# A change to a kernel

A Trainium2 kernel in Tile. Each change is traced through the code before it is run; then its result is given, and at the end why.

## The inputs

From the reference program:

~~~python
D_MODEL = 1024
BATCH = 1
SEQ = 512
DEPTH = 1
MEM_LEN = 256
POOL_WINDOWS = (2, 4, 8, 16)
POOL_GROUPS = 4
POOL_GROUP_DIM = D_MODEL // 8
POOL_DIM = POOL_GROUPS * POOL_GROUP_DIM
MLA_HEADS = 8
QK_NOPE_DIM = 128
QK_ROPE_DIM = 64
V_HEAD_DIM = 128
Q_LORA_RANK = 384
KV_LORA_RANK = 256
MLA_V_DIM = MLA_HEADS * V_HEAD_DIM
ROPE_THETA = 10000.0
Q_BLOCK = 128
XATTN_HEADS = 4
XATTN_HEAD_DIM = 128
XATTN_DIM = XATTN_HEADS * XATTN_HEAD_DIM
N_BRANCHES = 3
IN_SPLIT_SIZES = (POOL_DIM, Q_LORA_RANK, KV_LORA_RANK, QK_ROPE_DIM, XATTN_DIM, N_BRANCHES * D_MODEL)
D_IN = sum(IN_SPLIT_SIZES)
N_GROUPS = 4
EXPERTS_PER_GROUP = 8
N_EXPERTS = N_GROUPS * EXPERTS_PER_GROUP
TOP_K = 2
D_EXPERT = D_MODEL // 4
MOE_BLOCK = 128
RMS_EPS = 1e-6
NEG_INF = -1e30
kernel_name = "hybrid_pool_mla_memxattn_hmoe"
~~~

The reference program's inputs, by name, type and shape:

~~~text
x: float32 [1, 512, 1024]
mem: float32 [1, 256, 1024]
positions: int32 [1, 512]
mix_norm_g: float32 [1, 1024]
w_in: float32 [1, 1024, 4800]
gate_b: float32 [1, 3, 1024]
q_norm_g: float32 [1, 384]
w_uq: float32 [1, 384, 1536]
kv_norm_g: float32 [1, 256]
w_uk: float32 [1, 256, 1024]
w_uv: float32 [1, 256, 1024]
pool_w: float32 [1, 4, 128, 128]
pool_scale: float32 [1, 512]
mem_norm_g: float32 [1, 1024]
w_mem_kv: float32 [1, 1024, 1024]
w_br_pool: float32 [1, 512, 1024]
w_br_mla: float32 [1, 1024, 1024]
w_br_mem: float32 [1, 512, 1024]
w_out: float32 [1, 1024, 1024]
ffn_norm_g: float32 [1, 1024]
w_router_group: float32 [1, 1024, 4]
b_router_group: float32 [1, 4]
w_router_expert: float32 [1, 1024, 32]
b_router_expert: float32 [1, 32]
w_gate_e: float32 [1, 32, 1024, 256]
w_up_e: float32 [1, 32, 1024, 256]
w_down_e: float32 [1, 32, 256, 1024]
final_norm_g: float32 [1024]
~~~

## The kernel

This version passes the check below. Parts that the changes do not touch are left out, as marked.

~~~python
from contextlib import ExitStack
import numpy as np
import concourse.bass as bass
import concourse.tile as tile
from concourse import mybir
from concourse._compat import with_exitstack
F32 = mybir.dt.float32
F32R = mybir.dt.float32r
BF16 = mybir.dt.bfloat16
I32 = mybir.dt.int32
AF = mybir.ActivationFunctionType
OP = mybir.AluOpType
AX = mybir.AxisListType.X
PSUM = bass.MemoryType.PSUM
DRAM = bass.MemoryType.DRAM
T = 512
D = 1024
MEM = 256
KD = 8
HEADS = 8
XHEADS = 4
WINDOWS = (2, 4, 8, 16)
NG = 4
EPG = 8
NE = 32
DE = 256
CAP = 64
EPS = 1e-6
BIG = 1024.0
NEG = -1e30
PE_PAIRS = 4
C_IDENT, C_ONES, C_IOTA1, C_TOKS, C_IO4, C_IO32 = 0, 128, 256, 384, 512, 516
C_TOKID, C_TILE, C_INVF, C_SGN, C_CNT, C_END = 548, 552, 556, 557, 558, 622
B_IDENT, B_ONES, B_MASK, B_TRI = 0, 128, 256, 384
P_MIX, P_MEM, P_Q, P_KV, P_PS, P_GB, P_FFN, P_END = 0, 8, 16, 19, 21, 25, 49, 57
@with_exitstack
def trunk_and_moe(ctx, tc, a, out):
    nc = tc.nc
    v, s, g, pe = nc.vector, nc.scalar, nc.gpsimd, nc.tensor
    def pool(name, **kw):
        return tc.tile_pool(name=name, bufs=1, reuse_waits="tile", **kw)
    opened = []
    class Scope:
        def __init__(self, name, **kw):
            self.cm = pool(name, **kw)
            self.p = self.cm.__enter__()
            opened.append(self)
        def close(self):
            self.cm.__exit__(None, None, None)
            opened.remove(self)
    cst = Scope("cst").p
    U = Scope("u").p
# ... lines 53 to 58 left out
    PA = PAs.p
    n = [0]
    def nm(b):
        n[0] += 1
        return f"{b}{n[0]}"
    def ut(dt=F32, shape=(128, 512)):
        return U.tile(list(shape), dt, tag="u", name=nm("u"), bufs=25)
    def gt(dt=F32, shape=(128, 512)):
        return G1.tile(list(shape), dt, tag="g", name=nm("g"), bufs=36)
    def mt(dt=F32, shape=(128, 512)):
        return G2.tile(list(shape), dt, tag="m", name=nm("m"), bufs=6)
    def rt(dt=F32, shape=(128, 1024)):
        return U.tile(list(shape), dt, tag="r", name=nm("r"), bufs=3)
    def bank(p, tag, bufs, shape=(128, 512)):
        return p.tile(list(shape), F32, tag=tag, name=nm(tag), bufs=bufs)
    def mmb():
        return bank(PA, "mm", 4)
    K = cst.tile([128, C_END], F32, name="K")
    PR = cst.tile([128, P_END], F32, name="PR")
    KB = cst.tile([128, 512], BF16, name="KB")
    ident = K[:, C_IDENT:C_IDENT + 128]
    ones = K[:, C_ONES:C_ONES + 128]
    eps = cst.tile([128, 1], F32, name="eps")
    wr = cst.tile([128, KD, 36], F32, name="wr")
    brb = cst.tile([128, 36], F32, name="brb")
    sync = nc.sync
    def sub_lo(lo, x, hi, eng):
        eng.tensor_tensor(lo, x, hi.bitcast(F32), op=OP.subtract)
    def split(hi, lo, x, eng=None, scale=None):
        if scale is None:
            s.copy(hi, x)
            sub_lo(lo, x, hi, eng or v)
        else:
            s.activation(hi, x, AF.Copy, scale=scale)
            v.scalar_tensor_tensor(lo, x, scale, hi.bitcast(F32), op0=OP.mult, op1=OP.subtract)
    def rsqrt(dst, ms, inv):
        s.activation(dst, ms, AF.Sqrt, bias=eps[:, 0:1], scale=inv)
        v.reciprocal(dst, dst)
    chunks = [("w_in", c, 1024) for c in range(6)]
    chunks += [("pool_w", None, 512)] + [("w_in", c, 1024) for c in range(6, 10)]
    chunks += [("w_mk", c, 1024) for c in range(4)] + [("w_mv", c, 1024) for c in range(4)]
    chunks += [("w_in", c, 1024) for c in range(10, 14)]
    chunks += [("w_in", 14 + b * 8 + d, 1024) for b in (1, 0, 2) for d in range(KD)]
    chunks += [("w_bpm", d, 1024) for d in range(KD)]
    chunks += [("w_r_", 0, 384), ("w_v", 0, 512), ("w_qk", 0, 640)]
    for h in range(HEADS):
        if h + 1 < HEADS:
            chunks.append(("w_qk", h + 1, 640))
        if h < 6:
            chunks.append(("w_v", (h + 1) // 2, 512) if h % 2 else ("w_r_", h // 2 + 1, 384))
    chunks += [("w_bl", d, 1024) for d in range(KD)] + [("w_o", d, 1024) for d in range(KD)]
    LD = 3
    class Stream:
        raw, done, at = {}, {}, 0
        nload = nsplit = 0
        def load(self, upto):
            while self.nload < min(upto, len(chunks)):
                name, i, cols = chunks[self.nload]
                r = rt()
                sync.dma_start(r[:, :cols], a[name] if i is None else a[name][i])
                self.raw[self.nload] = r
                self.nload += 1
        def split(self, upto):
            while self.nsplit < min(upto, len(chunks)):
                c = self.nsplit
                cols = chunks[c][2]
                r = self.raw.pop(c)
                hi = G2.tile([128, 1024], F32R, tag="wh", name=nm("wh"), bufs=3)
                lo = G2.tile([128, 1024], F32R, tag="wl", name=nm("wl"), bufs=3)
                s.copy(hi[:, :cols], r[:, :cols])
                sub_lo(lo[:, :cols], r[:, :cols], hi[:, :cols], v if c % 3 == 0 else g)
                self.done[c] = (hi, lo)
                self.nsplit += 1
        def use(self, name, i, ahead=1):
            c = self.at
            assert chunks[c][:2] == (name, i), (chunks[c], name, i)
            self.at += 1
            self.split(c + 1 + ahead)
            self.load(self.nsplit + LD)
            return self.done.pop(c)
    WS = Stream()
    def mm3(ps, terms, start=True, stop=True):
        m = len(terms)
        for i, (lh, ll, rh, rl) in enumerate(terms):
            pe.matmul(ps, lhsT=lh, rhs=rh, start=start and i == 0, stop=False)
            pe.matmul(ps, lhsT=lh, rhs=rl, start=False, stop=False)
        for i, (lh, ll, rh, rl) in enumerate(terms):
            pe.matmul(ps, lhsT=ll, rhs=rh, start=False, stop=stop and i == m - 1)
    def kterms(w, rhs, n=KD, base=0):
        return [(w[0][:, (base + k) * 128:(base + k + 1) * 128], w[1][:, (base + k) * 128:(base + k + 1) * 128], rhs[k][0], rhs[k][1])
                for k in range(n)]
    late = []
    def defer(n, f):
        late.append([n, f])
    def tick():
        for e in late:
            e[0] -= 1
        for e in [e for e in late if e[0] <= 0]:
            late.remove(e)
            e[1]()
    order = tc.manual_schedule()
    order.__enter__()
    sync.dma_start(PR, a["params"])
    g.memset(eps, EPS)
    xs, acc, acc2 = [], None, None
    sqs = []
    for k in range(KD):
        xr = mt()
        sync.dma_start(xr, a["xT"][:, k])
        if k == 0:
            WS.load(1)
# ... lines 170 to 172 left out
        gk = PR[:, P_MIX + k:P_MIX + k + 1]
        split(h, l, xr, scale=gk)
        if k == 0:
            WS.split(1)
        xs.append((h, l))
        sq = gt()
        if k % 2:
            s.activation(sq, xr, AF.Square)
            if acc is None:
                acc = sq
            else:
                v.tensor_tensor(acc, acc, sq, op=OP.add)
        else:
            g.tensor_tensor(sq, xr, xr, op=OP.mult)
            if acc2 is None:
                acc2 = sq
            else:
                sqs.append(sq)
    sync.dma_start(K, a["consts"])
    for sq in sqs:
        v.tensor_tensor(acc2, acc2, sq, op=OP.add)
    v.tensor_tensor(acc, acc, acc2, op=OP.add)
    rx = gt()
    def unit(name, i, rhs):
        w = WS.use(name, i)
        ps = mmb()
        mm3(ps, kterms(w, rhs))
        tick()
        return ps
    def inproj(c):
        return unit("w_in", c, xs)
    def scaled(ps, alloc, eng=None):
        z = alloc()
        v.tensor_tensor(z, ps, rx, op=OP.mult)
        return z
    def latent_start(pss):
        zs = [scaled(ps, gt) for ps in pss]
        sq = []
        for z in zs:
            q = mt()
            s.activation(q, z, AF.Square)
            sq.append(q)
        return zs, sq
    def latent_end(st, gcol, res):
        zs, sq = st
        ps = mmb()
        for i, q in enumerate(sq):
            pe.matmul(ps, lhsT=ones, rhs=q, start=i == 0, stop=i == len(sq) - 1)
        r = mt()
        rsqrt(r, ps, 1.0 / (128 * len(zs)))
        for i, z in enumerate(zs):
            v.scalar_tensor_tensor(z, z, PR[:, gcol + i:gcol + i + 1], r, op0=OP.mult, op1=OP.mult)
            h, l = gt(F32R), gt(F32R)
            split(h, l, z, g)
            res.append((h, l))
    p0 = inproj(0)
    p1 = inproj(1)
    ps = mmb()
    pe.matmul(ps, lhsT=ones, rhs=acc, start=True, stop=True)
    rsqrt(rx, ps, 1.0 / D)
    kb = mt()
    sync.dma_start(kb, a["consts_b"])
    s.copy(KB, kb)
    sync.dma_start(wr, a["w_r"])
    sync.dma_start(brb, a["b_r"].broadcast_to([128, 36]))
    ckv, cq = [], []
    p2 = inproj(2)
    lkv = latent_start((p0, p1))
    p3 = inproj(3)
    p4 = inproj(4)
    latent_end(lkv, P_KV, ckv)
    lq = latent_start((p2, p3, p4))
    pos = mt(I32)
    sync.dma_start(pos, a["positions"].broadcast_to([128, T]))
    ang = gt()
    v.tensor_copy(ang, pos)
    v.tensor_scalar(ang, ang, K[:, C_INVF:C_INVF + 1], None, op0=OP.mult)
    TWO_PI = 2.0 * np.pi
    c1 = 6.28125
    c2 = 2029.0 / 2 ** 20
    c3 = float(TWO_PI - c1 - c2)
    MAGIC = 12582912.0
    PI_LO = 3.1415925
    sgn = K[:, C_SGN:C_SGN + 1]
    tabs = []
    def table(quarter):
        t, m = gt(), mt()
        v.tensor_scalar(m, ang, 1.0 / TWO_PI, 0.25 * quarter, op0=OP.mult, op1=OP.add)
        v.tensor_scalar(m, m, MAGIC, -MAGIC, op0=OP.add, op1=OP.add)
        v.scalar_tensor_tensor(t, m, -c1, ang, op0=OP.mult, op1=OP.add)
        v.scalar_tensor_tensor(t, m, -c2, t, op0=OP.mult, op1=OP.add)
        v.scalar_tensor_tensor(t, m, -c3, t, op0=OP.mult, op1=OP.add)
        v.tensor_scalar(t, t, float(np.pi / 2) * quarter, PI_LO, op0=OP.add, op1=OP.min)
        v.tensor_scalar(t, t, -PI_LO, None, op0=OP.max)
        s.activation(t, t, AF.Sin)
        tabs.append(t)
    table(1)
    table(0)
    cos, sin = tabs
    v.tensor_scalar(sin, sin, sgn, None, op0=OP.mult)
    def rope_a(src):
        x, b = mt(), mt()
        for q in range(4):
            o = (q ^ 1) * 32
            s.copy(b[q * 32:(q + 1) * 32], src[o:o + 32])
        v.tensor_tensor(x, src, cos, op=OP.mult)
        g.tensor_tensor(b, b, sin, op=OP.mult)
        g.tensor_tensor(x, x, b, op=OP.add)
        return x
    p5 = inproj(5)
    latent_end(lq, P_Q, cq)
    kr = scaled(p5, mt)
    K2, kl = gt(F32R), gt(F32R)
    split(K2, kl, rope_a(kr))
    ms = []
    macc = [None]
    def mem_prep(k2):
        mr = mt(F32, (128, 2, MEM))
        sync.dma_start(mr, a["memT"][:, 2 * k2:2 * k2 + 2])
        h, l = ut(F32R, (128, 2, MEM)), ut(F32R, (128, 2, MEM))
        for j in range(2):
            split(h[:, j], l[:, j], mr[:, j], scale=PR[:, P_MEM + 2 * k2 + j:P_MEM + 2 * k2 + j + 1])
            ms.append((h[:, j], l[:, j]))
        sq = mt()
        s.activation(sq, mr.rearrange("p a b -> p (a b)"), AF.Square)
        if macc[0] is None:
            macc[0] = sq
        else:
            g.tensor_tensor(macc[0], macc[0], sq, op=OP.add)
    yp = [None] * 4
    pw = WS.use("pool_w", None)
    for gi, w in enumerate(WINDOWS):
        u = scaled(inproj(6 + gi), mt)
        cur = u
        d = 1
        while d < w:
            nx = mt()
            v.tensor_tensor(nx[:, d:], cur[:, d:], cur[:, :T - d], op=OP.add)
            g.tensor_copy(nx[:, :d], cur[:, :d])
            cur = nx
            d *= 2
        e = w - 1
        v.tensor_tensor(cur[:, :e], cur[:, :e], K[:, C_CNT + 16 * gi:C_CNT + 16 * gi + e], op=OP.mult)
        v.scalar_tensor_tensor(cur, cur, 1.0 / w, u, op0=OP.mult, op1=OP.subtract)
        h, l = mt(F32R), mt(F32R)
        split(h, l, cur, g)
        def mix(gi=gi, h=h, l=l):
            ps = mmb()
            sl = slice(gi * 128, (gi + 1) * 128)
            mm3(ps, [(pw[0][:, sl], pw[1][:, sl], h, l)])
            yh, yl = gt(F32R), gt(F32R)
            split(yh, yl, ps, scale=PR[:, P_PS + gi:P_PS + gi + 1])
            yp[gi] = (yh, yl)
        defer(1, mix)
        mem_prep(gi)
    g.tensor_tensor(macc[0][:, :MEM], macc[0][:, :MEM], macc[0][:, MEM:], op=OP.add)
    rm = gt()
    rmp = cst.tile([128, 2], F32, name="rmp")
    def mem_norm():
        st = mmb()
        pe.matmul(st[:, :MEM], lhsT=ones, rhs=macc[0][:, :MEM], start=True, stop=True)
        rsqrt(rm[:, :MEM], st[:, :MEM], 1.0 / D)
        st = mmb()
        for j in range(2):
            pe.matmul(st[:, j:j + 1], lhsT=macc[0][:, j * 128:(j + 1) * 128], rhs=ones[:, 0:1], start=True, stop=True)
        rsqrt(rmp, st[:, 0:2], 1.0 / D)
    km = []
    for h_ in range(XHEADS):
        w = WS.use("w_mk", h_)
        ps = mmb()
        mm3(ps[:, :MEM], kterms(w, ms))
        if h_ == 0:
            tick()
            mem_norm()
        t = mt()
        v.tensor_tensor(t[:, :MEM], ps[:, :MEM], rm[:, :MEM], op=OP.mult)
        kk = gt(F32R)
        split(kk[:, :MEM], kk[:, MEM:], t[:, :MEM])
        km.append(kk)
    vps = [mmb(), mmb()]
    for c in range(4):
        w = WS.use("w_mv", c)
        for j in range(2):
            js = slice(j * 128, (j + 1) * 128)
            mm3(vps[j], [(ms[2 * c + i][0][:, js], ms[2 * c + i][1][:, js], w[0][:, i * 512:(i + 1) * 512], w[1][:, i * 512:(i + 1) * 512])
                         for i in range(2)], start=c == 0, stop=c == 3)
    vm = []
    for j in range(2):
        h, l = gt(F32R), gt(F32R)
        split(h, l, vps[j], scale=rmp[:, j:j + 1])
        vm.append((h, l))
    xq = []
    for h_ in range(XHEADS):
        z = scaled(inproj(10 + h_), mt)
        h, l = ut(F32R), ut(F32R)
        split(h, l, z, scale=128.0 ** -0.5)
        xq.append((h, l))
    def softmax(S, w):
        st4 = cst.tile([128, 4], F32, tag="st4", name=nm("st4"), bufs=6)
        v.reduce_max(st4[:, 0:1], S[:, :w], axis=AX, negate=True)
        P = mt()
        s.activation(P[:, :w], S[:, :w], AF.Exp, bias=st4[:, 0:1], accum_out=st4[:, 1:2])
        def finish():
            v.reciprocal(st4[:, 2:3], st4[:, 1:2])
            g.tensor_scalar(P[:, :w], P[:, :w], st4[:, 2:3], 1.0, op0=OP.mult, op1=OP.mult)
        return P, finish
    def ptile():
        return G2.tile([128, 1664], F32R, tag="pt", name=nm("pt"), bufs=2)
    G1big = cst.tile([128, KD, T], F32, tag="acc", name="g1big", bufs=1)
    gates = [[None] * KD for _ in range(3)]
    gext = []
    def gate_alloc(b, d):
        if b == 1:
            return G1big[:, d]
        if b == 0 or d == 0:
            return ut()
        if d <= 5:
            return gt()
        if not gext:
            gext.append(ptile())
        return gext[0][:, (d - 6) * 512:(d - 5) * 512].bitcast(F32)
    sig = []
    def gate_units():
        for b in (1, 0, 2):
            for d in range(KD):
                w = WS.use("w_in", 14 + b * 8 + d)
                ps = mmb()
                tm = kterms(w, xs)
                for k, (lh, ll, rh, rl) in enumerate(tm):
# ... lines 402 to 407 left out
                t = gate_alloc(b, d)
                v.tensor_tensor(t, ps, rx, op=OP.mult)
                gates[b][d] = t
                c = P_GB + b * 8 + d
                f = (lambda t=t, c=c: s.activation(t, t, AF.Sigmoid, bias=PR[:, c:c + 1]))
                if sig is not None and mem_busy[0]:
                    sig.append(f)
                else:
                    f()
                yield
    mem_busy = [True]
    GU = gate_units()
    def fill():
        next(GU, None)
        tick()
    zero = rt()
    g.memset(zero, 0.0)
    Y = dram.tile([2 * T, D], F32, name="Y")
    for i in range(8):
        sync.dma_start(Y[i * 128:(i + 1) * 128], zero)
    ym = []
    for h_ in range(XHEADS):
        qh, ql = xq[h_]
        ph, pl = ptile(), ptile()
        Ps = []
        for i in range(4):
            S = bank(PA, "s", 2)
            qs = slice(i * 128, (i + 1) * 128)
            mm3(S[:, :MEM], [(qh[:, qs], ql[:, qs], km[h_][:, :MEM], km[h_][:, MEM:])])
            P, fin = softmax(S, MEM)
            Ps.append(P)
            defer(1, fin)
            if i % 2:
                fill()
        for i in range(4):
            qs = slice(i * 128, (i + 1) * 128)
            tp = bank(PA, "tp", 2, (128, 4, 128))
            for j in range(2):
                pe.transpose(tp[:, j], Ps[i][:, j * 128:(j + 1) * 128], ident)
            dh = ph[:, :1024].rearrange("p (j q) -> p j q", j=2)[:, :, qs]
            dl = pl[:, :1024].rearrange("p (j q) -> p j q", j=2)[:, :, qs]
            split(dh, dl, tp[:, 0:2])
            if i % 2:
                fill()
        ps = mmb()
        hs = slice(h_ * 128, (h_ + 1) * 128)
        mm3(ps, [(vm[j][0][:, hs], vm[j][1][:, hs], ph[:, j * T:(j + 1) * T], pl[:, j * T:(j + 1) * T]) for j in range(2)])
        h, l = gt(F32R), gt(F32R)
        split(h, l, ps)
        ym.append((h, l))
        fill()
    mem_busy[0] = False
    for f in sig:
        f()
    for _ in GU:
        tick()
    part = gates[0]
    for d in range(KD):
        w = WS.use("w_bpm", d)
        res = []
        for j, y in enumerate((yp, ym)):
            ps = mmb()
            mm3(ps, kterms(w, y, 4, 4 * j))
            res.append(ps)
        v.tensor_tensor(part[d], res[0], part[d], op=OP.mult)
        v.tensor_tensor(gates[2][d], res[1], gates[2][d], op=OP.mult)
        g.tensor_tensor(part[d], part[d], gates[2][d], op=OP.add)
        gates[2][d] = None
    scale = 192.0 ** -0.5
    Q2, V, QK, PT, yb = {}, {}, {}, {}, [None] * HEADS
    def proj_r(p):
        w = WS.use("w_r_", p)
        ps = mmb()
        mm3(ps, kterms(w, cq, 3))
        x, b = mt(), mt()
        for q in range(4):
            o = (q ^ 1) * 32
            s.copy(b[q * 32:(q + 1) * 32], ps[o:o + 32])
        v.tensor_tensor(x, ps, cos, op=OP.mult)
        g.tensor_tensor(b, b, sin, op=OP.mult)
        g.tensor_tensor(x, x, b, op=OP.add)
        Q2[p] = [gt(F32R), gt(F32R)]
        def rest():
            A, B = Q2[p]
            s.activation(A[0:64], x[0:64], AF.Copy, scale=scale)
            s.activation(B[64:128], x[64:128], AF.Copy, scale=scale)
            v.scalar_tensor_tensor(A[64:128], x[0:64], scale, A[0:64].bitcast(F32), op0=OP.mult, op1=OP.subtract)
            v.scalar_tensor_tensor(B[0:64], x[64:128], scale, B[64:128].bitcast(F32), op0=OP.mult, op1=OP.subtract)
        defer(3, rest)
    def proj_v(p, half, w):
        if half == 0:
            V[p] = []
        ps = mmb().rearrange("p (a b) -> p a b", a=2)
        for i in range(2):
            ts_ = slice((2 * half + i) * 128, (2 * half + i + 1) * 128)
            mm3(ps[:, i], [(ckv[k][0][:, ts_], ckv[k][1][:, ts_], w[0][:, k * 256:(k + 1) * 256], w[1][:, k * 256:(k + 1) * 256])
                           for k in range(2)])
        h, l = ut(F32R, (128, 2, 256)), ut(F32R, (128, 2, 256))
        split(h, l, ps)
        V[p] += [(h[:, 0], l[:, 0]), (h[:, 1], l[:, 1])]
    def proj_q(h_):
        w = WS.use("w_qk", h_)
        ps = mmb()
        mm3(ps, kterms(w, cq, 3))
        qh, ql = ut(F32R), ut(F32R)
        split(qh, ql, ps, scale=scale)
        QK[h_] = [qh, ql, w]
    def proj_k(h_):
        w = QK[h_].pop()
        ps = mmb()
        mm3(ps, kterms(w, ckv, 2, 3))
        kh, kl_ = ut(F32R), ut(F32R)
        split(kh, kl_, ps)
        QK[h_] += [kh, kl_]
    def scores(h_, i):
        qh, ql, kh, kl_ = QK[h_]
        A = Q2[h_ // 2][h_ % 2]
# ... lines 525 to 527 left out
        S = bank(PA, "s", 2)
        mm3(S[:, :w], [(qh[:, qs], ql[:, qs], kh[:, :w], kl_[:, :w])], stop=False)
        pe.matmul(S[:, :w], lhsT=A[:, qs], rhs=K2[:, :w], start=False, stop=False)
        pe.matmul(S[:, :w], lhsT=A[rb, qs], rhs=kl[rb, :w], start=False, stop=False)
        pe.matmul(S[:, i * 128:w], lhsT=KB[:, 0:128], rhs=KB[:, B_MASK:B_MASK + 128], start=False, stop=True)
        P, fin = softmax(S, w)
        PT[h_, i] = P
        defer(1, fin)
    def trans(h_, i):
        P = PT.pop((h_, i))
        if i == 3:
            PT[h_] = (ptile(), ptile())
        ph, pl = PT[h_]
        tp = bank(PA, "tp", 2, (128, 4, 128))
        for j in range(i + 1):
            pe.transpose(tp[:, j], P[:, j * 128:(j + 1) * 128], ident)
        split(score_blocks(ph, i), score_blocks(pl, i), tp[:, :i + 1])
    def mix_v(h_):
        ph, pl = PT.pop(h_)
        vv = V[h_ // 2]
        ps = mmb()
        hs = slice((h_ % 2) * 128, (h_ % 2) * 128 + 128)
        for j in range(4):
            o, wd_ = 512 * j, T - j * 128
            mm3(ps[:, j * 128:], [(vv[j][0][:, hs], vv[j][1][:, hs], ph[:, o:o + wd_], pl[:, o:o + wd_])], start=j == 0, stop=j == 3)
        h, l = gt(F32R), gt(F32R)
        split(h, l, ps)
        yb[h_] = (h, l)
    proj_r(0)
    tick()
    w = WS.use("w_v", 0)
    proj_v(0, 0, w)
    tick()
    proj_v(0, 1, w)
    tick()
    proj_q(0)
    tick()
    proj_k(0)
    tick()
    bl = {}
    def lat(d, ks, stop=False):
        if d not in bl:
            bl[d] = (WS.use("w_bl", d, 0 if d == 2 else 1), mmb())
        w, ps = bl[d]
        tm = [(w[0][:, k * 128:(k + 1) * 128], w[1][:, k * 128:(k + 1) * 128], yb[k][0], yb[k][1]) for k in ks]
        mm3(ps, tm, start=ks[0] == 0, stop=stop)
    for h_ in range(HEADS):
        last = h_ == HEADS - 1
        scores(h_, 3)
        tick()
        if h_:
            trans(h_ - 1, 0)
        if last:
            lat(0, [0, 1, 2, 3])
        else:
            proj_q(h_ + 1)
        tick()
        if h_:
            mix_v(h_ - 1)
            tick()
        scores(h_, 2)
        tick()
        if last:
            lat(0, [4, 5])
        else:
            proj_k(h_ + 1)
        tick()
        trans(h_, 3)
        scores(h_, 1)
        tick()
        if last:
            lat(0, [6])
            lat(1, [0, 1])
        elif h_ < 6:
            p = h_ // 2 + 1
            if h_ % 2:
                w = WS.use("w_v", p)
                proj_v(p, 0, w)
            else:
                proj_r(p)
        tick()
        trans(h_, 2)
        scores(h_, 0)
        tick()
        if last:
            lat(1, [2, 3, 4])
        elif h_ < 6 and h_ % 2:
            proj_v(p, 1, w)
        tick()
        trans(h_, 1)
    tick()
    lat(1, [5, 6])
    trans(7, 0)
    lat(2, [0, 1, 2])
    mix_v(7)
    lat(2, [3, 4, 5, 6])
    merged = []
    mx = []
    def merge(d):
        ps = bl[d][1]
        t = mt()
        v.tensor_tensor(t, ps, G1big[:, d], op=OP.mult)
        g.tensor_tensor(t, t, part[d], op=OP.add)
        if d < 4:
            h, l = ut(F32R), ut(F32R)
        elif d == 4:
            h, l = ut(F32R), mt(F32R)
        else:
            if not mx:
                mx.extend([ptile(), ptile()])
            h, l = (e[:, (d - 5) * 512:(d - 4) * 512] for e in mx)
        split(h, l, t)
        merged.append((h, l))
    for d in range(3):
        lat(d, [7], stop=True)
        if d == 0:
            WS.split(WS.at + 1)
        merge(d)
    for d in range(3, KD):
        lat(d, list(range(KD)), stop=True)
        merge(d)
    G1s.close()
    W1 = Scope("w1", side="right").p
    W = {}
    def load_expert(e):
        p, q, b = (W1, "a", 3) if e % 5 < 3 else (W2, "b", 2)
        gu = p.tile([128, KD, 2 * DE], F32, tag="gu" + q, name=nm("gu"), bufs=b)
        wd = p.tile([128, 2, D], F32, tag="wd" + q, name=nm("wd"), bufs=b)
        sync.dma_start(gu, a["w_e"][e, :, 0:4096].rearrange("p (k f) -> p k f", k=KD))
        sync.dma_start(wd, a["w_e"][e, :, 4096:6144].rearrange("p (k f) -> p k f", k=2))
        W[e] = (gu, wd)
    X2 = []
    ssum = None
    def o_unit(d, ks):
        if d not in bl:
            bl[d] = (WS.use("w_o", d), (mmb() if d < 2 else bank(PB, "mm", 2)))
        w, ps = bl[d]
        tm = kterms(w, merged)
        if ks == 0:
            for k in range(5):
                pe.matmul(ps, lhsT=tm[k][0], rhs=tm[k][2], start=k == 0, stop=False)
                pe.matmul(ps, lhsT=tm[k][0], rhs=tm[k][3], start=False, stop=False)
        else:
            for k in range(5, KD):
                pe.matmul(ps, lhsT=tm[k][0], rhs=tm[k][2], start=False, stop=False)
# ... lines 673 to 675 left out
    def o_post(d, xr, xg):
        for t in range(4):
            pe.matmul(lgs[t][:, 0:36], lhsT=xg[:, t * 128:(t + 1) * 128], rhs=wr[:, d], start=d == 0, stop=d == KD - 1)
        tp = bank(PB, "tr", 2, (128, 4, 128))
        for t in range(4):
            pe.transpose(tp[:, t], xg[:, t * 128:(t + 1) * 128], ident)
        h, l = ut(F32R, (128, 4, 128)), ut(F32R, (128, 4, 128))
        split(h, l, tp)
        X2.append((h, l))
        tp = bank(PB, "tr", 2, (128, 4, 128))
        for t in range(4):
            pe.transpose(tp[:, t], xr[:, t * 128:(t + 1) * 128], ident)
        s.copy(ACC[:, :, d], tp)
    bl.clear()
    ACC = cst.tile([128, 4, KD, 128], F32, tag="acc", name="ACC", bufs=1)
    PAs.close()
    PBs = Scope("pb", space=PSUM)
    PB = PBs.p
    mmb = lambda: bank(PB, "mm", 2)
    lgs = [bank(PB, "lg", 4, (128, 64)) for _ in range(4)]
    pend = None
    for d in range(KD):
        xr = mt()
        sync.dma_start(xr, a["xT"][:, d])
        o_unit(d, 0)
        if pend:
            o_post(*pend)
        o_unit(d, 1)
        v.tensor_tensor(xr, bl[d][1], xr, op=OP.add)
        xg = mt()
        s.activation(xg, xr, AF.Copy, scale=PR[:, P_FFN + d:P_FFN + d + 1])
        sq = mt()
        if d == KD - 1:
            s.activation(sq, xr, AF.Square)
        else:
            g.tensor_tensor(sq, xr, xr, op=OP.mult)
        if ssum is None:
            ssum = sq
        else:
            (v if d == KD - 1 else g).tensor_tensor(ssum, ssum, sq, op=OP.add)
        pend = (d, xr, xg)
        if 1 <= d <= 3:
            load_expert(d - 1)
    o_post(*pend)
    st = mmb()
    for t in range(4):
        pe.matmul(st[:, t:t + 1], lhsT=ssum[:, t * 128:(t + 1) * 128], rhs=ones[:, 0:1], start=True, stop=True)
    G2s.close()
    W2 = Scope("w2").p
    load_expert(3)
    load_expert(4)
    r2 = cst.tile([128, 4], F32, name="r2")
    rsqrt(r2, st[:, 0:4], 1.0 / D)
    R1 = ut(F32, (128, 4, 128))
    L = R1[:, :, 0:36]
    for t in range(4):
        v.scalar_tensor_tensor(L[:, t], lgs[t][:, 0:36], r2[:, t:t + 1], brb, op0=OP.mult, op1=OP.add)
    sm = cst.tile([128, 16, 4], F32, name="sm")
    def bc(x, *shape):
        while len(x.shape) < len(shape):
            x = x.unsqueeze(len(x.shape))
        return x.broadcast_to(list(shape))
    def row(c, w):
        return K[:, c:c + w].unsqueeze(1).broadcast_to([128, 4, w])
    def first_max(dst, x, tmp, mx, ix, c, w):
        v.tensor_reduce(mx, x, axis=AX, op=OP.max)
        v.tensor_tensor(tmp, x, bc(mx, 128, 4, w), op=OP.is_equal)
        v.scalar_tensor_tensor(tmp, tmp, -100.0, row(c, w), op0=OP.mult, op1=OP.add)
        v.tensor_reduce(ix, tmp, axis=AX, op=OP.min)
        v.tensor_tensor(dst, tmp, bc(ix, 128, 4, w), op=OP.is_equal)
    R2 = ut(F32, (128, 4, 128))
# ... lines 747 to 753 left out
    v.tensor_tensor(Le.rearrange("p t (a b) -> p t a b", a=4), L[:, :, 4:36].rearrange("p t (a b) -> p t a b", a=4),
                    pen.unsqueeze(3).broadcast_to([128, 4, 4, 8]), op=OP.add)
    A1 = R2[:, :, 64:96]
    A2 = R2[:, :, 96:128]
# ... lines 758 to 764 left out
    for t in range(4):
        for j in range(t):
            pe.matmul(cps[:, t], lhsT=KB[:, B_ONES:B_ONES + 128], rhs=Ab[:, j], start=j == 0, stop=False)
        pe.matmul(cps[:, t], lhsT=KB[:, B_TRI:B_TRI + 128], rhs=Ab[:, t], start=t == 0, stop=True)
    code = cst.tile([128, 4, NE], F32, name="code")
    v.scalar_tensor_tensor(code, cps, 1.0, Ab, op0=OP.add, op1=OP.mult)
# ... lines 771 to 776 left out
    v.scalar_tensor_tensor(sm[:, 9], sm[:, 8], 1.0, sm[:, 6], op0=OP.add, op1=OP.mult)
    v.reciprocal(sm[:, 10], sm[:, 9])
    v.tensor_tensor(sm[:, 11], sm[:, 10], sm[:, 8], op=OP.mult)
    Wd = R1[:, :, 96:128]
# ... lines 781 to 787 left out
    v.tensor_tensor(Rw, t32, bc(sm[:, 12], 128, 4, 32), op=OP.mult)
    v.scalar_tensor_tensor(Rw, A2, float(T), Rw, op0=OP.mult, op1=OP.add)
    INF = cst.tile([128, 4, NE // 2, 10], F32R, name="INF")
    I6 = INF[:, :, :, 0:6].rearrange("p t a (b c) -> p t a b c", b=2)
    def pairs(x):
        return x.rearrange("p t (a b) -> p t a b", b=2)
# ... lines 794 to 801 left out
    for t in range(4):
        pe.matmul(mps, lhsT=KB[:, B_ONES:B_ONES + 128], rhs=Ab[:, t], start=t == 0, stop=t == 3)
    v.reduce_max(sm[:, 13, 0:1], mps, axis=AX)
    flag = cst.tile([128, 1], I32, name="flag")
    v.tensor_scalar(flag, sm[:, 13, 0:1], float(CAP), None, op0=OP.is_gt)
    order.__exit__(None, None, None)
    PBs.close()
    PC = Scope("pc", space=PSUM).p
    iota = K[:, C_IOTA1:C_IOTA1 + 128].rearrange("p (a b) -> p a b", a=2).unsqueeze(1).broadcast_to([128, 4, 2, CAP])
    toks = K[:, C_TOKS:C_TOKS + 128].unsqueeze(1).broadcast_to([128, 4, 128])
    def pair(cd, inf, wts, scatter):
        P = ut(F32R, (128, 4, 2, CAP))
        v.tensor_tensor(P, iota, cd.unsqueeze(3).broadcast_to([128, 4, 2, CAP]), op=OP.is_equal)
        P2 = P.rearrange("p t a b -> p t (a b)")
        ips = bank(PC, "inf", 1, (128, 10))
        for t in range(4):
            pe.matmul(ips, lhsT=P2[:, t], rhs=inf[:, t], start=t == 0, stop=t == 3)
        it = cst.tile([128, 16], F32, tag="it", name=nm("it"), bufs=2)
# ... lines 820 to 825 left out
        if scatter:
            ix = cst.tile([128, 1], I32, tag="ix", name=nm("ix"), bufs=2)
# ... lines 828 to 831 left out
        for c in range(2):
# ... lines 833 to 838 left out
            x = ut(F32, (128, 4, 128))
            s.copy(x, ps)
            xe.append(x)
        gu = bank(PC, "gu", 1)
        for k in range(KD):
# ... lines 844 to 846 left out
        aa = ut()
        s.activation(aa[:, 0:256], gu[:, 0:256], AF.Silu, scale=rs)
        v.scalar_tensor_tensor(aa[:, 0:256], gu[:, 256:512], rs, aa[:, 0:256], op0=OP.mult, op1=OP.mult)
        tp = bank(PC, "at", 1, (128, 2, 128))
        for j in range(2):
            pe.transpose(tp[:, j], aa[:, j * 128:(j + 1) * 128], ident)
        aT = aa[:, 256:512].rearrange("p (a b) -> p a b", a=2)
        s.copy(aT, tp)
        yp_ = []
        for hf in range(2):
# ... lines 857 to 874 left out
        tk = cst.tile([128, 4], F32, tag="tk", name=nm("tk"), bufs=2)
        v.tensor_scalar(tk, K[:, C_TILE:C_TILE + 4], it[:, 6:7], -1.0, op0=OP.subtract, op1=OP.mult)
        PT = ut(F32R, (128, 4, 128))
        v.tensor_tensor(PT, toks, tk.unsqueeze(2).broadcast_to([128, 4, 128]), op=OP.is_equal)
# ... lines 879 to 886 left out
    NP = NE // 2
# ... lines 888 to 899 left out
    with tc.If(nc.values_load(flag[0:1, 0:1], min_val=0, max_val=1) > 0):
        cdd = dram.tile([NP, 128, 4, 2], F32, name="cdd")
        ind = dram.tile([NP, 128, 4, 10], F32, name="ind")
# ... lines 903 to 905 left out
        with tc.For_i(0, NP, 1) as p:
# ... lines 907 to 913 left out
            for b in range(2):
                gu = W1.tile([128, KD, 2 * DE], F32, tag="gua", name=nm("gu"), bufs=3)
                wd = W1.tile([128, 2, D], F32, tag="wda", name=nm("wd"), bufs=3)
# ... lines 917 to 925 left out
    fs = cst.tile([128, 8], F32, name="fs")
# ... lines 927 to 929 left out
        s.activation(junk, x, AF.Square, accum_out=fs[:, 2 * t:2 * t + 1])
# ... lines 931 to 935 left out
def score_blocks(t, i):
    b = t[:, 128 * i:128 * i + 128]
    return bass.AP(tensor=b.tensor, offset=b.offset, ap=[list(b.ap[0]), [384, i + 1], [1, 128]])
def layout(i):
# ... lines 940 to 946 left out
    c[:, C_IOTA1:C_IOTA1 + 128] = np.tile(np.arange(1, CAP + 1), 2)
# ... lines 948 to 954 left out
    c[:, C_INVF] = np.tile(invf, 4)
    c[:, C_SGN] = np.tile(np.repeat(np.array([-1.0, 1.0]), 32), 2)
    for gi, w in enumerate(WINDOWS):
        c[:, C_CNT + 16 * gi:C_CNT + 16 * (gi + 1)] = np.float32(w) / np.minimum(np.arange(16) + 1, w).astype(np.float32)
    def cols(x, m):
        return x.reshape(m, 128).T
    p = np.concatenate([cols(i["mix_norm_g"], 8), cols(i["mem_norm_g"], 8), cols(i["q_norm_g"], 3), cols(i["kv_norm_g"], 2),
                        cols(i["pool_scale"], 4), cols(i["gate_b"], 24), cols(i["ffn_norm_g"], 8)], axis=1)
    def ktile(w):
        return w.reshape(-1, 128, w.shape[1]).transpose(1, 0, 2)
    def mtiles(w, m):
        k = w.shape[0] // 128
        return f(w.reshape(k, 128, m, 128).transpose(2, 1, 0, 3).reshape(m, 128, k * 128))
# ... lines 968 to 987 left out
        "w_mk": mtiles(wmk[:, :512], 4),
# ... lines 989 to 993 left out
        "w_bl": mtiles(i["w_br_mla"][0], 8),
        "w_o": mtiles(i["w_out"][0], 8),
        "w_r": f(np.concatenate([ktile(i["w_router_group"][0]), ktile(i["w_router_expert"][0])], axis=2)),
# ... lines 997 to 1000 left out
def kernel(**inputs):
    import concourse.bacc as bacc
    from concourse.bass_utils import run_bass_kernel_spmd
    arrays = layout({k: np.asarray(x) for k, x in inputs.items()})
    nc = bacc.Bacc("TRN2", target_bir_lowering=False, num_devices=1)
    aps = {k: nc.dram_tensor(f"in_{k}", x.shape, mybir.dt.from_np(x.dtype), kind="ExternalInput").ap() for k, x in arrays.items()}
    out = nc.dram_tensor("out_0_dram", (1, T, D), F32, kind="ExternalOutput").ap()
    with tile.TileContext(nc) as tc:
        trunk_and_moe(tc, aps, out)
    r = run_bass_kernel_spmd(nc, [{f"in_{k}": x for k, x in arrays.items()}], core_ids=[0])
    return r.results[0]["out_0_dram"]
~~~

## The check

Each version is built for the chip and then run in the instruction-level simulator with its race detector on. The run must end, and the outputs must be finite and agree with the reference within bounds. A version can fail by a data race, a semaphore race, a deadlock, NaN or inf, wrong values, a read of memory that it has not written, or a refusal by the build. The simulator fills memory that was never written with NaN and refuses most reads of bytes that still belong to an earlier tile. Tile gives a tile its slot at its first write; tiles of one tag take their slots in the order in which the code first writes them, while other ready work may be reordered; a deadlock over slots is found when the kernel is built.

## Change 1, to the kernel above

~~~diff
--- before.py
+++ after.py
@@ -126,7 +126,9 @@
                 hi = G2.tile([128, 1024], F32R, tag="wh", name=nm("wh"), bufs=3)
                 lo = G2.tile([128, 1024], F32R, tag="wl", name=nm("wl"), bufs=3)
                 s.copy(hi[:, :cols], r[:, :cols])
-                sub_lo(lo[:, :cols], r[:, :cols], hi[:, :cols], v if c % 3 == 0 else g)
+                name = chunks[c][0]
+                on_v = name in ("w_bl", "w_o") or c < 2 or (name in ("w_mk", "w_mv") and c % 2)
+                sub_lo(lo[:, :cols], r[:, :cols], hi[:, :cols], v if on_v else g)
                 self.done[c] = (hi, lo)
                 self.nsplit += 1
         def use(self, name, i, ahead=1):
@@ -205,85 +207,23 @@
         z = alloc()
         v.tensor_tensor(z, ps, rx, op=OP.mult)
         return z
-    def latent_start(pss):
-        zs = [scaled(ps, gt) for ps in pss]
-        sq = []
-        for z in zs:
-            q = mt()
-            s.activation(q, z, AF.Square)
-            sq.append(q)
-        return zs, sq
-    def latent_end(st, gcol, res):
-        zs, sq = st
+    def squared(z):
+        q = mt()
+        s.activation(q, z, AF.Square)
+        return q
+    def latent_norm(sq):
         ps = mmb()
         for i, q in enumerate(sq):
             pe.matmul(ps, lhsT=ones, rhs=q, start=i == 0, stop=i == len(sq) - 1)
         r = mt()
-        rsqrt(r, ps, 1.0 / (128 * len(zs)))
+        rsqrt(r, ps, 1.0 / (128 * len(sq)))
+        return r
+    def latent_end(zs, r, gcol, res):
         for i, z in enumerate(zs):
             v.scalar_tensor_tensor(z, z, PR[:, gcol + i:gcol + i + 1], r, op0=OP.mult, op1=OP.mult)
             h, l = gt(F32R), gt(F32R)
             split(h, l, z, g)
             res.append((h, l))
-    p0 = inproj(0)
-    p1 = inproj(1)
-    ps = mmb()
-    pe.matmul(ps, lhsT=ones, rhs=acc, start=True, stop=True)
-    rsqrt(rx, ps, 1.0 / D)
-    kb = mt()
-    sync.dma_start(kb, a["consts_b"])
-    s.copy(KB, kb)
-    sync.dma_start(wr, a["w_r"])
-    sync.dma_start(brb, a["b_r"].broadcast_to([128, 36]))
-    ckv, cq = [], []
-    p2 = inproj(2)
-    lkv = latent_start((p0, p1))
-    p3 = inproj(3)
-    p4 = inproj(4)
-    latent_end(lkv, P_KV, ckv)
-    lq = latent_start((p2, p3, p4))
-    pos = mt(I32)
-    sync.dma_start(pos, a["positions"].broadcast_to([128, T]))
-    ang = gt()
-    v.tensor_copy(ang, pos)
-    v.tensor_scalar(ang, ang, K[:, C_INVF:C_INVF + 1], None, op0=OP.mult)
-    TWO_PI = 2.0 * np.pi
-    c1 = 6.28125
-    c2 = 2029.0 / 2 ** 20
-    c3 = float(TWO_PI - c1 - c2)
-    MAGIC = 12582912.0
-    PI_LO = 3.1415925
-    sgn = K[:, C_SGN:C_SGN + 1]
-    tabs = []
-    def table(quarter):
-        t, m = gt(), mt()
-        v.tensor_scalar(m, ang, 1.0 / TWO_PI, 0.25 * quarter, op0=OP.mult, op1=OP.add)
-        v.tensor_scalar(m, m, MAGIC, -MAGIC, op0=OP.add, op1=OP.add)
-        v.scalar_tensor_tensor(t, m, -c1, ang, op0=OP.mult, op1=OP.add)
-        v.scalar_tensor_tensor(t, m, -c2, t, op0=OP.mult, op1=OP.add)
-        v.scalar_tensor_tensor(t, m, -c3, t, op0=OP.mult, op1=OP.add)
-        v.tensor_scalar(t, t, float(np.pi / 2) * quarter, PI_LO, op0=OP.add, op1=OP.min)
-        v.tensor_scalar(t, t, -PI_LO, None, op0=OP.max)
-        s.activation(t, t, AF.Sin)
-        tabs.append(t)
-    table(1)
-    table(0)
-    cos, sin = tabs
-    v.tensor_scalar(sin, sin, sgn, None, op0=OP.mult)
-    def rope_a(src):
-        x, b = mt(), mt()
-        for q in range(4):
-            o = (q ^ 1) * 32
-            s.copy(b[q * 32:(q + 1) * 32], src[o:o + 32])
-        v.tensor_tensor(x, src, cos, op=OP.mult)
-        g.tensor_tensor(b, b, sin, op=OP.mult)
-        g.tensor_tensor(x, x, b, op=OP.add)
-        return x
-    p5 = inproj(5)
-    latent_end(lq, P_Q, cq)
-    kr = scaled(p5, mt)
-    K2, kl = gt(F32R), gt(F32R)
-    split(K2, kl, rope_a(kr))
     ms = []
     macc = [None]
     def mem_prep(k2):
@@ -293,16 +233,47 @@
         for j in range(2):
             split(h[:, j], l[:, j], mr[:, j], scale=PR[:, P_MEM + 2 * k2 + j:P_MEM + 2 * k2 + j + 1])
             ms.append((h[:, j], l[:, j]))
-        sq = mt()
+        sq = gt()
         s.activation(sq, mr.rearrange("p a b -> p (a b)"), AF.Square)
         if macc[0] is None:
             macc[0] = sq
         else:
             g.tensor_tensor(macc[0], macc[0], sq, op=OP.add)
+    p0 = inproj(0)
+    p1 = inproj(1)
+    ps = mmb()
+    pe.matmul(ps, lhsT=ones, rhs=acc, start=True, stop=True)
+    rsqrt(rx, ps, 1.0 / D)
+    kb = mt()
+    sync.dma_start(kb, a["consts_b"])
+    s.copy(KB, kb)
+    ckv, cq = [], []
+    p2 = inproj(2)
+    zk = [scaled(p0, gt), scaled(p1, gt)]
+    sk = [squared(z) for z in zk]
+    p3 = inproj(3)
+    zq = [scaled(p2, gt)]
+    sq_ = [squared(zq[0])]
+    p4 = inproj(4)
+    zq.append(scaled(p3, gt))
+    sq_.append(squared(zq[1]))
+    rk = latent_norm(sk)
+    p5 = inproj(5)
+    zq.append(scaled(p4, gt))
+    sq_.append(squared(zq[2]))
+    latent_end(zk, rk, P_KV, ckv)
+    mem_prep(0)
     yp = [None] * 4
     pw = WS.use("pool_w", None)
+    kr = None
     for gi, w in enumerate(WINDOWS):
-        u = scaled(inproj(6 + gi), mt)
+        pu = inproj(6 + gi)
+        if gi == 0:
+            kr = scaled(p5, gt)
+            rq = latent_norm(sq_)
+        if gi < 3:
+            mem_prep(gi + 1)
+        u = scaled(pu, mt)
         cur = u
         d = 1
         while d < w:
@@ -323,27 +294,26 @@
             yh, yl = gt(F32R), gt(F32R)
             split(yh, yl, ps, scale=PR[:, P_PS + gi:P_PS + gi + 1])
             yp[gi] = (yh, yl)
-        defer(1, mix)
-        mem_prep(gi)
+        defer(2, mix)
+        if gi == 1:
+            latent_end(zq, rq, P_Q, cq)
     g.tensor_tensor(macc[0][:, :MEM], macc[0][:, :MEM], macc[0][:, MEM:], op=OP.add)
     rm = gt()
     rmp = cst.tile([128, 2], F32, name="rmp")
-    def mem_norm():
-        st = mmb()
-        pe.matmul(st[:, :MEM], lhsT=ones, rhs=macc[0][:, :MEM], start=True, stop=True)
-        rsqrt(rm[:, :MEM], st[:, :MEM], 1.0 / D)
-        st = mmb()
-        for j in range(2):
-            pe.matmul(st[:, j:j + 1], lhsT=macc[0][:, j * 128:(j + 1) * 128], rhs=ones[:, 0:1], start=True, stop=True)
-        rsqrt(rmp, st[:, 0:2], 1.0 / D)
+    st = mmb()
+    pe.matmul(st[:, :MEM], lhsT=ones, rhs=macc[0][:, :MEM], start=True, stop=True)
+    s.activation(rm[:, :MEM], st[:, :MEM], AF.Sqrt, bias=eps[:, 0:1], scale=1.0 / D)
+    st = mmb()
+    for j in range(2):
+        pe.matmul(st[:, j:j + 1], lhsT=macc[0][:, j * 128:(j + 1) * 128], rhs=ones[:, 0:1], start=True, stop=True)
+    rsqrt(rmp, st[:, 0:2], 1.0 / D)
+    v.reciprocal(rm[:, :MEM], rm[:, :MEM])
     km = []
     for h_ in range(XHEADS):
         w = WS.use("w_mk", h_)
         ps = mmb()
         mm3(ps[:, :MEM], kterms(w, ms))
-        if h_ == 0:
-            tick()
-            mem_norm()
+        tick()
         t = mt()
         v.tensor_tensor(t[:, :MEM], ps[:, :MEM], rm[:, :MEM], op=OP.mult)
         kk = gt(F32R)
@@ -374,7 +344,7 @@
         s.activation(P[:, :w], S[:, :w], AF.Exp, bias=st4[:, 0:1], accum_out=st4[:, 1:2])
         def finish():
             v.reciprocal(st4[:, 2:3], st4[:, 1:2])
-            g.tensor_scalar(P[:, :w], P[:, :w], st4[:, 2:3], 1.0, op0=OP.mult, op1=OP.mult)
+            v.tensor_scalar(P[:, :w], P[:, :w], st4[:, 2:3], None, op0=OP.mult)
         return P, finish
     def ptile():
         return G2.tile([128, 1664], F32R, tag="pt", name=nm("pt"), bufs=2)
@@ -456,6 +426,50 @@
         split(h, l, ps)
         ym.append((h, l))
         fill()
+    sgn = K[:, C_SGN:C_SGN + 1]
+    ang = gt()
+    TWO_PI = 2.0 * np.pi
+    c1 = 6.28125
+    c2 = 2029.0 / 2 ** 20
+    c3 = float(TWO_PI - c1 - c2)
+    MAGIC = 12582912.0
+    PI_LO = 3.1415925
+    def angles():
+        pos = mt(I32)
+        sync.dma_start(pos, a["positions"].broadcast_to([128, T]))
+        v.tensor_copy(ang, pos)
+        v.tensor_scalar(ang, ang, K[:, C_INVF:C_INVF + 1], None, op0=OP.mult)
+    def table(quarter):
+        t, m = gt(), mt()
+        v.tensor_scalar(m, ang, 1.0 / TWO_PI, 0.25 * quarter, op0=OP.mult, op1=OP.add)
+        v.tensor_scalar(m, m, MAGIC, -MAGIC, op0=OP.add, op1=OP.add)
+        v.scalar_tensor_tensor(t, m, -c1, ang, op0=OP.mult, op1=OP.add)
+        v.scalar_tensor_tensor(t, m, -c2, t, op0=OP.mult, op1=OP.add)
+        v.scalar_tensor_tensor(t, m, -c3, t, op0=OP.mult, op1=OP.add)
+        v.tensor_scalar(t, t, float(np.pi / 2) * quarter, PI_LO, op0=OP.add, op1=OP.min)
+        v.tensor_scalar(t, t, -PI_LO, None, op0=OP.max)
+        return t
+    def swap(src):
+        b = mt()
+        for q in range(4):
+            o = (q ^ 1) * 32
+            s.copy(b[q * 32:(q + 1) * 32], src[o:o + 32])
+        return b
+    angles()
+    fill()
+    cos = table(1)
+    fill()
+    sin = table(0)
+    fill()
+    s.activation(cos, cos, AF.Sin)
+    s.activation(sin, sin, AF.Sin)
+    v.tensor_scalar(sin, sin, sgn, None, op0=OP.mult)
+    b = swap(kr)
+    v.tensor_tensor(kr, kr, cos, op=OP.mult)
+    v.tensor_tensor(b, b, sin, op=OP.mult)
+    v.tensor_tensor(kr, kr, b, op=OP.add)
+    K2, kl = gt(F32R), gt(F32R)
+    split(K2, kl, kr)
     mem_busy[0] = False
     for f in sig:
         f()
@@ -479,10 +493,7 @@
         w = WS.use("w_r_", p)
         ps = mmb()
         mm3(ps, kterms(w, cq, 3))
-        x, b = mt(), mt()
-        for q in range(4):
-            o = (q ^ 1) * 32
-            s.copy(b[q * 32:(q + 1) * 32], ps[o:o + 32])
+        x, b = mt(), swap(ps)
         v.tensor_tensor(x, ps, cos, op=OP.mult)
         g.tensor_tensor(b, b, sin, op=OP.mult)
         g.tensor_tensor(x, x, b, op=OP.add)
@@ -627,7 +638,7 @@
         ps = bl[d][1]
         t = mt()
         v.tensor_tensor(t, ps, G1big[:, d], op=OP.mult)
-        g.tensor_tensor(t, t, part[d], op=OP.add)
+        v.tensor_tensor(t, t, part[d], op=OP.add)
         if d < 4:
             h, l = ut(F32R), ut(F32R)
         elif d == 4:
@@ -636,7 +647,7 @@
             if not mx:
                 mx.extend([ptile(), ptile()])
             h, l = (e[:, (d - 5) * 512:(d - 4) * 512] for e in mx)
-        split(h, l, t)
+        split(h, l, t, v if d == KD - 1 else g)
         merged.append((h, l))
     for d in range(3):
         lat(d, [7], stop=True)
~~~

### Trace

1. Hunks in the diff's order.
 - `Stream.split`: only the engine of `sub_lo` changes (v or g); tags wh, wl, r.
 - Front block: `latent_start` and the old `latent_end` become `squared`, `latent_norm` and a shorter `latent_end`. The rope tables, `rope_a`, K2/kl and the DMAs into `wr` and `brb` leave this place. Tags g, m, mm.
 - `mem_prep`: its square moves from tag m (6 slots) to tag g (36). The order of p0..p5 is rewritten; `kr = scaled(p5, gt)`.
 - Pool loop: `defer(2, mix)`, with `latent_end(zq, ...)` at gi == 1.
 - Memory norm runs inline; `tick()` runs at every w_mk.
 - `finish` moves from g to v with one scalar.
 - After the memory heads: `ang`, `cos`, `sin`, `swap`, K2, kl and three more `fill()` calls.
 - `proj_r` uses `swap`; `merge` changes engines.

2. Engine changes. Is each operand legal? The `sub_lo` operands are SBUF tiles hi, lo and r, so g may take them. `finish` scales P in SBUF by a [P,1] pointer on v. In `merge`, t and part[d] are in SBUF, and g or v may split them. `swap(ps)` reads PSUM with `s.copy`, and ScalarE may read PSUM. No GpSimd instruction gains a PSUM operand; the Trainium skill's PSUM page forbids that. This closes.

3. PSUM tag mm, 4 banks. At `inproj(2)` the live banks are p0, p1, the bank of ones×acc, and p2: four. `scaled(p0)` and `scaled(p1)` come before `inproj(3)`, and rsqrt has read the acc bank. Later p5 stays live through `pw` and `pu`; at gi == 0 `kr` reads it, then `latent_norm` takes a bank. With p5, pu and the norm bank that is three. At w_mk h_=0 the bank ps is live while `tick` runs mix(2), which takes one more. Closed with a bank to spare.

4. Tag m, 6 slots. Does `defer(2, mix)` hold too many h, l pairs? mix(0) is deferred at the end of gi=0, counts to 1 in `inproj(7)` and runs in `inproj(8)`.
 - gi=0: rq, u and one nx; then cur, h, l.
 - gi=1 (w=4): rq, h0, l0, u, nx1, nx2 = 6. The stt on cur frees u, so rq, h0, l0, cur, h1, l1 = 6. mr is read to the end before u is written.
 - gi=2: mix(0) has run and rq is released by `latent_end`. h1, l1, u and two of cur/nx = 5.
 - gi=3: h2, l2, u and two = 5. mix(2) runs at w_mk 0, mix(3) at w_mk 1, where t is the only other tile.
 Six is reached and not exceeded.

5. `squared` tiles: sk 2 plus sq_ 2 at p4, then rk makes 5. After `latent_norm(sk)` and p5: three sq_ plus rk. mr in `mem_prep(0)` makes at most 5, with rk already read by `latent_end`. Closed.

6. Tag g, 36 slots, first in the passing code as a baseline. The last gate allocation in tag g is b=2, d=5. Live there and read later: rx 1 (`v.tensor_tensor(t, ps, rx...)` for d=6, 7), ckv 4, cq 6, cos and sin 2, K2 and kl 2, yp 8, ym 8, gates[2][1..5] 5. The sum is 1+4+6+2+2+8+8+5 = 36, exactly the limit. So xs, whose allocation line is left out, cannot hold slots of this tag.

7. Tag g in the changed code, early phase. At gi=1 `latent_end`: rx 1, ckv 4, kr 1, macc 1, zq 3, cq up to 6, well below 36. Before the heads: rx 1, ckv 4, kr 1, cq 6, yp 8, km 4, vm 4 = 28. During the heads ym grows to 8 while km tiles fall away. This part closes.

8. Tag g after the heads. Each head calls `fill` after scores i=1, 3, after the transposes i=1, 3, and once at its end: 5, so 20 for four heads. Units 0..7 are b=1 (G1big), 8..15 are b=0 (ut), 16..19 are b=2, d=0..3; d=0 takes ut, d=1..3 take gt. Live: rx 1, ckv 4, kr 1, cq 6, yp 8, ym 8, gates 3 = 31. km, vm and rm are past their last reads.
 - `angles()`: ang, 32.
 - `fill()`: d=4, 33.
 - `table(1)`: cos, 34.
 - `fill()`: d=5, 35.
 - `table(0)`: sin, 36; ang gets its last read here and returns, 35.
 - `fill()`: d=6 goes to `gext`, tag pt, no slot of g.

9. Does `split(K2, kl, kr)` fit? `s.copy(hi, x)` first-writes K2: 36. Then `sub_lo(lo, x, hi, v)` first-writes kl while it reads kr, so kr cannot be released before it. The count is rx 1, ckv 4, cq 6, yp 8, ym 8, gates 5, cos 1, sin 1, kr 1, K2 1 = 36, and kl asks for a 37th.

10. What could free a slot before kl? rx is read by b=2, d=7, issued by `for _ in GU` after this split; its multiply is on v, behind the subtract. yp, ym and gates[2] are read in the w_bpm loop, later still. ckv and cq wait for the MLA projections, and cos and sin for `proj_r`. K2 is an input of the same subtract. The region runs inside `tc.manual_schedule()`, entered before the inputs and left only after `flag`, so the written order stands: the subtract waits for a slot, and every release is behind it on v or depends on work behind it. Were the d=7 multiply allowed ahead, rx would return its slot; under a manual order that escape is not expected.

11. Removed loads. Who now writes `wr` and `brb`? The only printed writes were `sync.dma_start(wr, a["w_r"])` and `sync.dma_start(brb, ...)`, deleted and added back in no hunk. `o_post` reads `wr[:, d]` as a matmul operand, and the logits read `brb`. That is a second fault, a read of memory never written, at a point far behind the K2/kl split.

12. Remaining places: `kr` is written from p5 after rx is ready, and `swap(kr)` writes all four 32-partition blocks of b before v reads it, and the in-place `kr` multiply follows swap's reads, a tracked dependency. rm's Sqrt is followed by `v.reciprocal` before km reads it. These close.

13. Weighing: two faults stand. The slot count of tag g (37 wanted, 36 given) stops the build at kl, given that the manual order holds. The unwritten `wr` and `brb` would be met next if the schedule were to get past that point. The slot deadlock is met first, so a deadlock is the forecast, with the unwritten router weights as the alternative.

Verdict before the run: it deadlocks (chance of passing: 3 in 100).

### Result

The version deadlocked.

~~~text
DeadlockException: Deadlock detected!
Tile r233_1074 (needed by I-1075, InstMemset from kernel.py::394) is waiting for a slot of tag 'r' of pool 'u' (bufs=3); all of that tag's slots are held by r214_966, r221_1003, r228_1040.
If the tiles on a line above must be live at the same time, raise bufs= for their tag or give some of them another tag.
  line 1019, in kernel: with tile.TileContext(nc) as tc:
~~~

## Trying a fix

`zero` (r233_1074) waits for one of three r slots. Arithmetic: `inproj(13)` uses chunk 22, splits through 23 and loads through 26, which leaves the raw tiles of 24, 25 and 26, likely the message's r214_966, r221_1003 and r228_1040. `g.memset(zero, 0.0)` stands before chunk 24's subtract in code. Before the change, 24 % 3 == 0 put that subtract on v, past the blocked g; `on_v` now puts it on g, behind the memset it must release. Moving the memset to v would block `reduce_max`, thus Exp and chunk 24's copy on s. A repair must return that raw tile without g: only w_in chunk 15 goes back to v. Two independent faults follow: steps 9 and 10's missing slot for kl, and step 11's deleted `wr` and `brb` loads. Both are mended.

~~~diff
--- before.py
+++ after.py
@@ -128,5 +128,5 @@
                 s.copy(hi[:, :cols], r[:, :cols])
                 name = chunks[c][0]
-                on_v = name in ("w_bl", "w_o") or c < 2 or (name in ("w_mk", "w_mv") and c % 2)
+                on_v = name in ("w_bl", "w_o") or c < 2 or (name in ("w_mk", "w_mv") and c % 2) or chunks[c][:2] == ("w_in", 15)
                 sub_lo(lo[:, :cols], r[:, :cols], hi[:, :cols], v if on_v else g)
                 self.done[c] = (hi, lo)
@@ -248,4 +248,6 @@
     sync.dma_start(kb, a["consts_b"])
     s.copy(KB, kb)
+    sync.dma_start(wr, a["w_r"])
+    sync.dma_start(brb, a["b_r"].broadcast_to([128, 36]))
     ckv, cq = [], []
     p2 = inproj(2)
@@ -468,7 +470,7 @@
     v.tensor_tensor(kr, kr, cos, op=OP.mult)
     v.tensor_tensor(b, b, sin, op=OP.mult)
-    v.tensor_tensor(kr, kr, b, op=OP.add)
+    v.tensor_tensor(b, kr, b, op=OP.add)
     K2, kl = gt(F32R), gt(F32R)
-    split(K2, kl, kr)
+    split(K2, kl, b)
     mem_busy[0] = False
     for f in sig:
~~~

Chunk 24's copy and subtract can finish while g waits, so `zero` takes its slot and the later g subtracts follow. The rope sum now lands in b, of tag m, so kr is released before K2 is written: 34 tiles of tag g plus K2 and kl make exactly 36. The router operands are written again. The risk is that tag g has no spare slot, tag m also reaches six, and a left-out line could hold another tile. Chance of passing: 77 in 100.

The patched version deadlocked.

~~~text
DeadlockException: Deadlock detected!
Tile r233_1076 (needed by I-1077, InstMemset from kernel.py::396) is waiting for a slot of tag 'r' of pool 'u' (bufs=3); all of that tag's slots are held by r214_968, r221_1005, r228_1042.
If the tiles on a line above must be live at the same time, raise bufs= for their tag or give some of them another tag.
  line 1021, in kernel: with tile.TileContext(nc) as tc:
~~~

### A second try, on top of the first

The first cause held, but its patch fell short: it named the wrong chunk, so the first fault stands. The held tiles are r214_968, r221_1005 and r228_1042; the waiting one is r233_1076. The names step by seven, as one xq unit draws wh, wl, r, mm, m and two u names; r228 is loaded in the last xq unit, so the three are chunks 24, 25 and 26. The gate chunks run `for b in (1, 0, 2)`, so chunk 23 is ("w_in", 22) and chunk 24 is ("w_in", 23). The patched pair ("w_in", 15) is chunk 32. Chunk 24's subtract thus stayed on g behind the memset that needs its slot. The condition has to name ("w_in", 23), as v is not blocked there.

~~~diff
--- before.py
+++ after.py
@@ -128,5 +128,5 @@
                 s.copy(hi[:, :cols], r[:, :cols])
                 name = chunks[c][0]
-                on_v = name in ("w_bl", "w_o") or c < 2 or (name in ("w_mk", "w_mv") and c % 2) or chunks[c][:2] == ("w_in", 15)
+                on_v = name in ("w_bl", "w_o") or c < 2 or (name in ("w_mk", "w_mv") and c % 2) or chunks[c][:2] == ("w_in", 23)
                 sub_lo(lo[:, :cols], r[:, :cols], hi[:, :cols], v if on_v else g)
                 self.done[c] = (hi, lo)
~~~

Chunk 24's copy on s and subtract on v wait only for work written before them, none of it behind the blocked memset, so its raw tile returns and `zero` gets the slot. Chunk 25 follows on g, as in the passing kernel. The run has not yet reached the K2 and kl cure, where tag g is counted at exactly 36, nor the reads of `wr` and `brb`; a miscount there, or a left-out line, is the remaining risk. Chance of passing: 80 in 100.

The patched version passed the check.

The run confirms the deadlock's cause: with chunk 24's subtract on v, the build ends and the check passes; it was not run on a chip. The patch cures the fault and gives up one subtract's move to g.

"A repair must return that raw tile without g" is false: a `zero` outside tag r, another place to mend, needs no raw tile back. Of "Two independent faults follow", the fault at `kl` is unproven, and so is "exactly 36": the tag g count guesses at left-out `gate_units` lines. No run tested the b and router hunks alone.

## Why change 1 failed

The deciding rule comes from the message and the code: where the written order is kept, as under `tc.manual_schedule()` here, a slot wait on one engine cannot be met by later work of that engine. The release has to come from work that is not behind the wait: earlier work of the same engine, or work of another engine whose own path to the release is not behind the wait.

Before the change the `c % 3` test met this by the chunk's number alone; nothing in `zero = rt()` asks for it.

On a chip. The build stops while the instructions are being ordered, so no program exists and nothing reaches a chip.

The trace in hindsight. The outcome was reached by a wrong cause: tag g at kl, where the message names tag r at the memset of `zero`. Step 2 closed the engine changes with "This closes" on operand legality only, without the queue order behind that memset. Step 3's own four live banks of four at `inproj(2)` leave no bank to spare there.

Step 13 is false: "stops the build at kl"; it stops at the memset. The deadlock that steps 9 and 10 build on a 37th slot at kl is not borne out by any run. Step 8's count took one whole unit per `fill`, which rests on left-out lines of `gate_units`, and the patched version releases `kr` earlier, so its pass does not test that count.

Step 11's unwritten `wr` and `brb` stand in the failing version as printed. No run reached them unwritten, and the patched version loads both.

To carry over. When a change moves work between engines, list which tiles of each tag are held at every first write of that tag. Where they fill all its slots, check that the release of at least one of them is neither queued behind that write on the same engine nor dependent on work that is.
